# A change to a kernel

A Trainium2 kernel in raw Bass. Each change is traced through the code before it is run; then its result is given, and at the end why.

## The inputs

From the reference program:

~~~python
D_MODEL = 1024
BATCH = 1
SEQ = 1024
DEPTH = 2
DEC_BATCH = 8
DEC_SEQ = 16
PAST_LEN = 128
CHUNK = 64
Q_BLOCK = 128
N_MIXERS = 2
N_MLA = (DEPTH + 1) // 2
N_SB = DEPTH // 2
MLA_HEADS = 8
MLA_NOPE = 128
MLA_ROPE = 64
MLA_V = 128
MLA_Q_LORA = 512
MLA_KV_LORA = 256
MLA_IN = MLA_Q_LORA + MLA_KV_LORA + MLA_ROPE
ROPE_THETA = 10000.0
SB_HEADS = 16
SB_HEAD_DIM = 64
SB_WIDTH = SB_HEADS * SB_HEAD_DIM
D_FF = 4 * D_MODEL
EPS = 1e-6
kernel_name = 'hybrid_mla_stickbreaking_streaming_step'
_drawn_inputs = setup_inputs
def setup_inputs(seed: int = 0) -> dict:
    key = jax.random.key(seed)
    ks = jax.random.split(key, 24)
    f32 = jnp.float32
    def w(k, shape, fan_in):
        return jax.random.normal(k, shape, f32) * (fan_in ** -0.5)
    def gain(k, shape):
        return 1.0 + 0.1 * jax.random.normal(k, shape, f32)
    return {
        'x_prompt': jax.random.normal(ks[0], (BATCH, SEQ, D_MODEL), f32),
        'x_sample': jax.random.normal(ks[1], (DEC_BATCH, DEC_SEQ, D_MODEL), f32),
        'cache_mla_ckv': jax.random.normal(ks[2], (N_MLA, DEC_BATCH, PAST_LEN, MLA_KV_LORA), f32),
        'cache_mla_krope': jax.random.normal(ks[3], (N_MLA, DEC_BATCH, PAST_LEN, MLA_ROPE), f32),
        'cache_sb_k': jax.random.normal(ks[4], (N_SB, DEC_BATCH, PAST_LEN, SB_HEADS, SB_HEAD_DIM), f32),
        'cache_sb_v': jax.random.normal(ks[5], (N_SB, DEC_BATCH, PAST_LEN, SB_HEADS, SB_HEAD_DIM), f32),
        'norm_mix': gain(ks[6], (DEPTH, D_MODEL)),
        'norm_mlp': gain(ks[7], (DEPTH, D_MODEL)),
        'norm_final': gain(ks[8], (D_MODEL,)),
        'mla_w_in': w(ks[9], (N_MLA, D_MODEL, MLA_IN), D_MODEL),
        'mla_g_q': gain(ks[10], (N_MLA, MLA_Q_LORA)),
        'mla_w_qb': w(ks[11], (N_MLA, MLA_Q_LORA, MLA_HEADS * (MLA_NOPE + MLA_ROPE)), MLA_Q_LORA),
        'mla_g_kv': gain(ks[12], (N_MLA, MLA_KV_LORA)),
        'mla_w_kvb': w(ks[13], (N_MLA, MLA_KV_LORA, MLA_HEADS * (MLA_NOPE + MLA_V)), MLA_KV_LORA),
        'mla_w_o': w(ks[14], (N_MLA, MLA_HEADS * MLA_V, D_MODEL), MLA_HEADS * MLA_V),
        'sb_w_in': w(ks[15], (N_SB, D_MODEL, 3 * SB_WIDTH), D_MODEL),
        'sb_w_o': w(ks[16], (N_SB, SB_WIDTH, D_MODEL), SB_WIDTH),
        'mlp_w_up': w(ks[17], (DEPTH, D_MODEL, D_FF), D_MODEL),
        'mlp_w_down': w(ks[18], (DEPTH, D_FF, D_MODEL), D_FF),
    }
def setup_inputs(seed=0):
    import zlib
    import numpy as np
    out = dict(_drawn_inputs(seed))
    spreads = {}
    factors = {'mla_g_q': 3.319}
    for name, (base, spread) in spreads.items():
        noise = np.random.default_rng([zlib.crc32(name.encode()), seed]).standard_normal(out[name].shape)
        drawn = base * np.exp(spread * noise) if base else spread * noise
        out[name] = __import__('jax').numpy.asarray(drawn.astype(out[name].dtype))
    for name, factor in factors.items():
        out[name] = (out[name] * factor).astype(out[name].dtype)
    return out
~~~

## The kernel

This version passes the check below. Parts that the changes do not touch are left out, as marked.

~~~python
from contextlib import ExitStack
import numpy as np
import concourse.bass as bass
from concourse import mybir
F32 = mybir.dt.float32
F32R = mybir.dt.float32r
BF16 = mybir.dt.bfloat16
ACT = mybir.ActivationFunctionType
ALU = mybir.AluOpType
AX = mybir.AxisListType
P = 128
D_MODEL = 1024
KT = D_MODEL // P
SEQ = 1024
DEC_BATCH, DEC_SEQ, PAST = 8, 16, 128
NPT = SEQ // P
# ... lines 17 to 22 left out
SB_HEADS, SB_DIM = 16, 64
# ... lines 24 to 27 left out
MLA_SCALE = float((NOPE + ROPE) ** -0.5)
SB_SCALE = float(SB_DIM ** -0.5)
MASKED = -1e30
KEYS = PAST + DEC_SEQ
GQ = 2 * P
# ... lines 33 to 44 left out
        self.sem, self.credit = nc.alloc_semaphore(name), credit
    def start(self, engine):
        engine.sem_inc(self.sem, self.credit)
    def wait(self, engine, count):
        engine.wait_ge(self.sem, count + self.credit)
def mla_input_stage(nc, io, scratch, raw):
    with nc.cleanup_on_exit(), ExitStack() as ctx:
        def sb(name, shape, dt=F32):
            return ctx.enter_context(nc.sbuf_tensor(name, shape, dt))
# ... lines 54 to 82 left out
        bank = ctx.enter_context(nc.psum_tensor("a_ps", [P, 8, 512], F32))
# ... lines 84 to 101 left out
        def _(sp):
# ... lines 103 to 116 left out
            sp.dma_start(gain_x[:], io["norm_mix"][0:1, :].broadcast_to([P, D_MODEL])).then_inc(s["a_gain"], 16)
# ... lines 118 to 123 left out
            for dst, src in (
                    (gain_q[:], io["mla_g_q"][0:1, :].broadcast_to([P, Q_LORA])),
                    (gain_kv[:], io["mla_g_kv"][0:1, :].broadcast_to([P, KV_LORA])),
# ... lines 127 to 225 left out
        def _(pool):
            pool.memset(half[:], -0.5).then_inc(s["a_half"], 1)
            pool.wait_ge(s["a_half"], 1)
            def inverse_rms(t, kind, n, squared, mean, done):
                pool.wait_ge(s[squared], t + 1)
                pool.tensor_scalar(means[:, t, kind:kind + 1], sums[:, t, kind:kind + 1], 1.0 / n, EPS,
                                   ALU.mult, ALU.add).then_inc(s[mean], 1)
# ... lines 233 to 251 left out
        def _(dve):
            def normalise_x(t):
# ... lines 254 to 256 left out
                dve.scalar_tensor_tensor(out=xn[:], in0=x_in[t % 2][:], scalar=rs[:, t, 0:1],
                                         in1=gain_x[:], op0=ALU.mult, op1=ALU.mult).then_inc(s["a_xn"], 1)
# ... lines 259 to 274 left out
            def rotate(out, parts, src, heads, t, mul_sem, done_sem, waits):
                for sem, v in waits:
                    dve.wait_ge(s[sem], v)
                table = [x[:, t:t + 1, :].rearrange("p o (i c) -> p o i c", i=2).broadcast_to(
                    [P, heads, 2, ROPE // 2]) for x in (cos_t[:], sin_t[:])]
                view = [x.rearrange("p (h i c) -> p h i c", h=heads, i=2) for x in (*parts, src)]
                dve.tensor_tensor(view[0], view[2], table[0], ALU.mult).then_inc(s[mul_sem], 1)
                dve.tensor_tensor(view[1], swap_halves(src, heads), table[1],
                                  ALU.mult).then_inc(s[mul_sem], 1)
                dve.wait_ge(s[mul_sem], 2 * (t + 1))
                twice = [x.rearrange("p (h o c) -> p h o c", h=heads, o=1).broadcast_to(
                    [P, heads, 2, ROPE]) for x in parts]
                dve.tensor_tensor(out.rearrange("p (h i c) -> p h i c", h=heads, i=2), *twice,
                                  ALU.add).then_inc(s[done_sem], 1)
# ... lines 289 to 306 left out
            for t in range(NT + 2):
# ... lines 308 to 311 left out
                if t < NT:
# ... lines 313 to 315 left out
                    dve.scalar_tensor_tensor(out=cq[:], in0=a1, scalar=rs[:, t, 1:2], in1=gain_q[:],
                                             op0=ALU.mult, op1=ALU.mult).then_inc(s["a_cq"], 1)
# ... lines 318 to 321 left out
                if t < NT:
# ... lines 323 to 326 left out
                    dve.scalar_tensor_tensor(out=ckv[t % 2][:], in0=a2[:, 0:KV_LORA],
                                             scalar=rs[:, t, 2:3], in1=gain_kv[:],
                                             op0=ALU.mult, op1=ALU.mult).then_inc(s["a_ckv"], 1)
# ... lines 330 to 408 left out
def score_columns(q):
    used = (q + 1) * P
    keys = max(used, 2 * P)
    first = P if keys == 640 else 0
    chunks, at = [], first
    while at < first + keys:
        end = min(512 * (at // 512 + 1), first + keys)
        chunks.append((at, end - at, at - first))
        at = end
    return first, chunks, used
# ... lines 419 to 424 left out
STEPS = 2 * NPT
# ... lines 426 to 436 left out
def mla_attention_stage(nc, io, scratch, raw):
# ... lines 438 to 443 left out
    with nc.cleanup_on_exit(), ExitStack() as ctx:
        def sb(name, shape, dt=F32):
            return ctx.enter_context(nc.sbuf_tensor(name, shape, dt))
# ... lines 447 to 450 left out
        kn = [sb(f"b_kn{s}", [P, 2, SEQ], F32R) for s in "hl"]
        v = [sb(f"b_v{s}", [P, NPT, 2 * VDIM], F32R) for s in "hl"]
        qr = sb("b_qr", [P, 2, SEQ], F32R)
        prob = [sb(f"b_p{u}", [P, SEQ]) for u in range(3)]
        pt = [[sb(f"b_pt{u}{s}", [P, NPT, GQ], F32R) for s in "hl"] for u in range(2)]
        o_st = [sb(f"b_o{u}", [P, GQ]) for u in range(2)]
        stat = sb("b_stat", [P, STEPS, 4])
        bank = ctx.enter_context(nc.psum_tensor("b_ps", [P, 8, 512], F32))
        score = [bank[:, 2 * u:2 * u + 2, :].rearrange("p b c -> p (b c)") for u in range(2)]
        cqT, ckvT, krT, ident = io["cqT"], io["ckvT"], io["krT"], io["ident"]
        def signal(name, credit=0):
            return Signal(nc, name, credit)
# ... lines 463 to 485 left out
        def _(sp):
            def load_weights(i):
                load_raw_weights(sp, io, raw, i, wq_in.sem, wkv_in.sem)
            def load_rotary(i):
                sp.dma_start(f32(qr[:]), scratch["qr"][bass.ds(2 * i, 2), :, 0:SEQ].rearrange(
                    "h p c -> p h c")).then_inc(qr_in.sem, 16)
            def store(i, g):
                o_done.wait(sp, i * GROUPS + g + 1)
                cols = slice((g % 4) * GQ, (g % 4 + 1) * GQ)
# ... lines 495 to 520 left out
        def _(act):
# ... lines 522 to 543 left out
            def body(i, last):
                def exponential(n):
                    first, _, used = score_columns(n % NPT)
# ... lines 547 to 549 left out
                    act.activation(prob[n % 3][:, 0:used], score[n % 2][:, first:first + used], ACT.Exp,
                                   bias=stat[:, n, 1:2], scale=MLA_SCALE,
# ... lines 552 to 562 left out
                def output(g):
                    pv_done.wait(act, GROUPS * i + g + 1)
                    o_out[g % 2].wait(act, 16 * (GROUPS // 2 * i + g // 2))
                    act.copy(o_st[g % 2][:], bank[:, 7, 0:GQ]).then_inc(o_done.sem, 1)
# ... lines 567 to 589 left out
        def _(dve):
# ... lines 591 to 617 left out
            def body(i, last):
                def maximum(n):
                    first, _, used = score_columns(n % NPT)
                    s_done.wait(dve, STEPS * i + n + 1)
                    exp_done.wait(dve, STEPS * i + n - 1)
                    dve.tensor_reduce(stat[:, n, 0:1], score[n % 2][:, first:first + used], AX.X, ALU.max,
                                      negate=True).then_inc(nmax.sem, 1)
                    nmax.wait(dve, STEPS * i + n + 1)
                    dve.tensor_scalar(stat[:, n, 1:2], stat[:, n, 0:1], MLA_SCALE, None,
                                      ALU.mult).then_inc(nbias.sem, 1)
                def normalise(n):
                    used = (n % NPT + 1) * P
# ... lines 630 to 632 left out
                    dve.tensor_scalar(prob[n % 3][:, 0:used], prob[n % 3][:, 0:used], stat[:, n, 3:4], None,
                                      ALU.mult).then_inc(normed.sem, 1)
# ... lines 635 to 667 left out
        def _(pe):
            proj.start(pe)
            pv_done.start(pe)
            def project(i, n, first=False):
                if n < 4 and not first:
# ... lines 673 to 686 left out
                else:
                    for j in range(2):
                        t = 2 * (n - Q_TASKS - K_TASKS) + j
                        for k in range(CT):
                            last = product(pe, ps[:, j * GQ:(j + 1) * GQ],
# ... lines 692 to 694 left out
            def body(i, is_last):
                def scores(n):
# ... lines 697 to 699 left out
                    first, chunks, used = score_columns(q)
                    for at, width, key in chunks:
                        out = score[n % 2][:, at:at + width]
# ... lines 703 to 707 left out
                    end = first + used
                    last = pe.matmul(score[n % 2][:, end - P:end], io["ident16"][:], io["chunk_mask"][:],
# ... lines 710 to 720 left out
                def values(g):
# ... lines 722 to 725 left out
                    for k, slot in order:
                        last = product(pe, bank[:, 7, 0:GQ],
# ... lines 728 to 757 left out
def mla_sample_stage(nc, io, scratch):
    assert (PAST + DEC_SEQ - 1) // CHUNK <= PAST // CHUNK
    with nc.cleanup_on_exit(), ExitStack() as ctx:
        def sb(name, shape, dt=F32):
            return ctx.enter_context(nc.sbuf_tensor(name, shape, dt))
        def signal(name, credit=0):
            return Signal(nc, name, credit)
# ... lines 765 to 778 left out
        bank = ctx.enter_context(nc.psum_tensor("c_ps", [P, 8, 512], F32))
        q_smp, ckvT, krT, ident = io["q_smp"], io["ckvT"], io["krT"], io["ident"]
        SMP = slice(SEQ, TOK)
# ... lines 782 to 808 left out
        def _(act):
# ... lines 810 to 824 left out
            def exponential(b):
# ... lines 826 to 828 left out
                act.activation(prob[b % 2][:], bank[:, 2 + b % 2, 0:KEYS], ACT.Exp, bias=stat[:, b, 1:2],
                               scale=MLA_SCALE, accum_out=stat[:, b, 2:3]).then_inc(exp_done.sem, 1)
# ... lines 831 to 857 left out
        def _(dve):
# ... lines 859 to 861 left out
            def new_keys(b):
                cols = slice(SEQ + b * DEC_SEQ, SEQ + (b + 1) * DEC_SEQ)
                if b >= 2:
                    s_done.wait(dve, b - 1)
                dve.tensor_tensor(keysT[b % 2][:, 0:CT, PAST:KEYS], f32(ckvT[0][:, :, cols]),
                                  f32(ckvT[1][:, :, cols]), ALU.add).then_inc(kt_new.sem, 1)
                dve.tensor_tensor(keysT[b % 2][:, CT, PAST:KEYS], f32(krT[0][:, cols]),
                                  f32(krT[1][:, cols]), ALU.add).then_inc(kt_new.sem, 1)
            def softmax(b):
# ... lines 871 to 874 left out
                dve.tensor_scalar(stat[:, b, 1:2], stat[:, b, 0:1], MLA_SCALE, None,
                                  ALU.mult).then_inc(nbias.sem, 1)
# ... lines 877 to 879 left out
                dve.tensor_scalar(prob[b % 2][:], prob[b % 2][:], stat[:, b, 3:4], None,
                                  ALU.mult).then_inc(normed.sem, 1)
# ... lines 882 to 963 left out
class NormToFeatures:
    def __init__(self, nc, ctx, name, x, gain, xn, junk, h_t, bank, ident):
        self.x, self.gain, self.xn, self.junk, self.h_t, self.bank = x, gain, xn, junk, h_t, bank
        self.ident = ident
        self.stat = ctx.enter_context(nc.sbuf_tensor(f"{name}_stat", [P, NT, 3], F32))
        self.half = ctx.enter_context(nc.sbuf_tensor(f"{name}_half", [P, 1], F32))
# ... lines 970 to 979 left out
    def pool_inverse_rms(self, pool, t):
        self.squared.wait(pool, t + 1)
        pool.tensor_scalar(self.stat[:, t, 1:2], self.stat[:, t, 0:1], 1.0 / D_MODEL, EPS,
                           ALU.mult, ALU.add).then_inc(self.mean.sem, 1)
# ... lines 984 to 986 left out
    def dve_scale(self, dve, t, stored=None):
# ... lines 988 to 992 left out
        dve.scalar_tensor_tensor(out=self.xn[t % 2][:], in0=self.x[:, t, :], scalar=self.stat[:, t, 2:3],
                                 in1=self.gain[:], op0=ALU.mult, op1=ALU.mult).then_inc(self.normed.sem, 1)
# ... lines 995 to 1021 left out
def output_and_mlp_stage(nc, io, scratch, layer, w_o, load_x, tokens, next_gain):
# ... lines 1023 to 1031 left out
    with nc.cleanup_on_exit(), ExitStack() as ctx:
        name = f"m{layer}"
        def sb(n, shape, dt=F32, stack=ctx):
            return stack.enter_context(nc.sbuf_tensor(f"{name}_{n}", shape, dt))
        def signal(n, credit=0):
            return Signal(nc, f"{name}_{n}", credit)
# ... lines 1038 to 1061 left out
        bank = ctx.enter_context(nc.psum_tensor(f"{name}_ps", [P, 8, 512], F32))
# ... lines 1063 to 1073 left out
        added = signal("add", 3)
# ... lines 1075 to 1080 left out
        def _(sp):
# ... lines 1082 to 1095 left out
            sp.dma_start(gain[:], io["norm_mlp"][layer:layer + 1, :].broadcast_to([P, D_MODEL])).then_inc(
# ... lines 1097 to 1105 left out
            def body(c, last):
# ... lines 1107 to 1114 left out
                sp.dma_start(gain_2[:], next_gain.broadcast_to([P, D_MODEL])).then_inc(gain_in.sem, 16)
# ... lines 1116 to 1207 left out
        def _(dve):
# ... lines 1209 to 1211 left out
            def add(t, half, count):
# ... lines 1213 to 1215 left out
                dve.tensor_tensor(x[:, t, cols], bank[:, 4 + n % 3, :], x[:, t, cols], ALU.add).then_inc(
# ... lines 1217 to 1229 left out
            for t in range(NT + 2):
                if load_x and t in (0, X_FIRST, NPT):
                    x_in[(0, X_FIRST, NPT).index(t)].wait(dve, 16)
                if t < NT:
                    for half in range(HALVES):
                        add(t, half, 0)
# ... lines 1236 to 1241 left out
            def body(c, last):
                for n in range(12):
# ... lines 1244 to 1247 left out
                    dve.tensor_tensor(sq[n % 2][:], relu[n % 2][:], relu[n % 2][:], ALU.mult).then_inc(
# ... lines 1249 to 1255 left out
                for t in range(NT + 2 if last else NT):
                    if t < NT:
                        for half in range(HALVES):
                            add(t, half, DOWN + DOWN * c)
# ... lines 1260 to 1316 left out
        def sb(name, shape, dt=F32):
            return ctx.enter_context(nc.sbuf_tensor(name, shape, dt))
        def signal(name, credit=0):
            return Signal(nc, name, credit)
# ... lines 1321 to 1327 left out
        bank = ctx.enter_context(nc.psum_tensor("d_ps", [P, 8, 512], F32))
# ... lines 1329 to 1383 left out
                act.copy(stage[n % 3][:], bank[:, 4 + n % 4, :]).then_inc(copied.sem, 1)
        def weights_rest(engine, n):
            w_hi.wait(engine, n + 1)
            raw, hi, lo = w[n % (2 * PIECES)]
            engine.tensor_tensor(lo[:], raw[:], f32(hi[:]), ALU.subtract).then_inc(w_lo[n % 2].sem, 1)
        @block.gpsimd
        def _(pool):
            for n in range(1, N, 2):
                weights_rest(pool, n)
        @block.vector
        def _(dve):
            for n in range(0, N, 2):
                weights_rest(dve, n)
        @block.tensor
        def _(pe):
            for n in range(TASKS):
                g, t = n // NT, n % NT
                if n >= 4:
                    copied.wait(pe, n - 3)
                for k in range(KT):
                    if t == 0 and k % 2 == 0:
                        piece = g * PIECES + k // 2
                        w_lo[piece % 2].wait(pe, piece // 2 + 1)
                    _, *piece = w[(g % 2) * PIECES + k // 2]
                    last = product(pe, bank[:, 4 + n % 4, :], [h[:, k, t * P:(t + 1) * P] for h in h_t],
                                   [m[:, k % 2, :] for m in piece], k == 0, k == KT - 1)
                last.then_inc(done.sem, 1)
class SbSchedule:
    PAIRS = SB_HEADS // 2
    PAIR_STEPS = 2 * NPT
    STEPS = 2 * PAIR_STEPS
    PREPARE_TASKS = [(kind, a, 4 * half, 4) for kind in range(2) for a in range(2) for half in range(2)]
    PREPARE_TASKS[-1:] = [(1, 1, 4, 2), (1, 1, 6, 2)]
    PREPARE = len(PREPARE_TASKS)
    PREPARE_AT = (0, 1, 2, 4, 5, 6, 8, 9, 10)
    VALUES_AT = 4
    UNITS, GROUPS = STEPS // 2, STEPS // 4
    AHEAD = 3
    VALUES_LAG = 1
    OUTPUT_LAG = 2
    @staticmethod
    def where(n):
        m = n % SbSchedule.PAIR_STEPS
        return n // SbSchedule.PAIR_STEPS % 2, m // 2 % 2, 2 * (m // 4) + m % 2
    @classmethod
    def tasks(cls, n, last):
        pair, _, q = cls.where(n)
        out = [("weights", t) for t in transpose_tasks(q)]
        m = n % cls.PAIR_STEPS
        if m in cls.PREPARE_AT and not (last and pair == 1):
            out.append(("prepare", cls.PREPARE_AT.index(m)))
        return out
    @classmethod
    def before(cls, n, last=False):
        return sum(len(cls.tasks(m, last)) for m in range(n))
def raw_heads(nc, ctx, name):
    return [ctx.enter_context(nc.sbuf_tensor(f"{name}_raw_{x}", [P, NPT, 2, n, SB_DIM], F32))
            for x, n in (("q", 2), ("k", 2), ("v", 1))]
RAW_LOADS = 4, 4, 1
def load_raw_heads(sp, io, scratch, raw, kind, p, done):
    rows = (scratch["q"][0:SEQ, :], *(io[f"new_p_sb_{x}"][0, 0].rearrange("s h c -> s (h c)") for x in "kv"))[kind]
    if kind == 2:
        sp.dma_start(raw[2][:].rearrange("p t a o c -> p t (a o c)"), rows.rearrange("(t p) n -> p t n", p=P)[
            :, :, bass.ds(p * 2 * SB_DIM, 2 * SB_DIM)]).then_inc(done, 16)
        return
    src = rows.rearrange("(t p) (h c) -> p t h c", p=P, h=SB_HEADS)
    for a in range(2):
        for twice in range(2):
            sp.dma_start(raw[kind][:, :, a, twice, :], src[:, :, 2 * p + a, :]).then_inc(done, 16)
def sb_attention_stage(nc, io, scratch, raw):
    S = SbSchedule
    BODIES = S.PAIRS // 2
    TASKS = S.before(S.STEPS)
    with nc.cleanup_on_exit(), ExitStack() as ctx:
        def sb(name, shape, dt=F32):
            return ctx.enter_context(nc.sbuf_tensor(name, shape, dt))
        def signal(name, credit=0):
            return Signal(nc, name, credit)
        q_st = [sb(f"e_q{u}", [P, 2, SEQ], F32R) for u in range(2)]
        k_tt = [[sb(f"e_k{u}{s}", [P, 2, SEQ], F32R) for s in "hl"] for u in range(2)]
        v = [[sb(f"e_v{u}{s}", [P, NPT, 3 * SB_DIM], F32R) for s in "hl"] for u in range(2)]
        raw_heads(nc, ctx, "e")
        v_raw = raw[2][:, :, :, 0, :]
        keep = [sb(f"e_u{u}", [P, SEQ]) for u in range(2)]
        take = [sb(f"e_b{u}", [P, SEQ]) for u in range(4)]
# ... lines 1469 to 1476 stand in the diff
        arrived = [*raw_in, v_in]
        s_done = signal("e_s")
        kept, taken = signal("e_kept", 2), signal("e_taken", 2)
        scanned, weighted = signal("e_scan", 2), signal("e_weighted", 2)
        t_done, t_hi, t_lo = signal("e_t"), signal("e_t_hi"), signal("e_t_lo", 3)
        pv_done, o_done = signal("e_pv", 2), signal("e_o", 1)
        const_done = signal("e_const")
        o_out = [signal(f"e_o_out{u}", 16) for u in range(2)]
        def task_bank(m):
            return bank[:, 4 + m % 3, :]
        def operand(pair, index):
            kind, a, tile, tiles = S.PREPARE_TASKS[index]
            cols = slice(tile * P, (tile + tiles) * P)
            if kind == 0:
                q = q_st[pair][:, a, cols]
                return q, q[SB_DIM:P, :], slice(SB_DIM, P)
            hi, lo = (k[:, a, cols] for k in k_tt[pair])
            return hi, lo, slice(0, P)
        def bodies(engine, body):
            with engine.Fori(0, BODIES - 1) as i:
                body(i, False)
            body(BODIES - 1, True)
        block = ctx.enter_context(nc.Block())
        @block.sync
        def _(sp):
            def load_queries_keys(p):
                for kind in range(2):
                    load_raw_heads(sp, io, scratch, raw, kind, p, raw_in[kind].sem)
            def load_values(p):
                load_raw_heads(sp, io, scratch, raw, 2, p, v_in.sem)
            def store(i, g):
                o_done.wait(sp, S.GROUPS * i + g + 1)
                cols = slice((g % 4) * GQ, (g % 4 + 1) * GQ)
                sp.dma_start(scratch["oT"][2 * i + g // 4, :, cols], o_st[g % 2][:]).then_inc(
                    o_out[g % 2].sem, 16)
            def body(i, last):
                for pair in range(2):
                    for g in range(4):
                        store(i, 4 * pair + g)
                        if g == 1 and not last:
                            v_lo.wait(sp, 2 * i + pair + 2)
                            load_values(2 * i + pair + 2)
                        if g == 2 and not last:
                            t_done.wait(sp, S.PREPARE + TASKS * i + S.before(
                                pair * S.PAIR_STEPS + S.PREPARE_AT[-1] + 1))
                            load_queries_keys(2 * i + pair + 2)
            for x in o_out:
                x.start(sp)
            for x, loads in zip(arrived, RAW_LOADS):
                sp.sem_inc(x.sem, 16 * loads)
            t_done.wait(sp, S.PREPARE)
            load_queries_keys(1)
            v_lo.wait(sp, 1)
            load_values(1)
            bodies(sp, body)
            for x in o_out:
                x.wait(sp, 16 * BODIES * S.GROUPS // 2)
        @block.scalar
        def _(act):
            kept.start(act)
            taken.start(act)
            o_done.start(act)
            def weights(i, n, last=False):
                first, _, used = score_columns(S.where(n)[2])
                z = score[n % 2][:, first:first + used]
                s_done.wait(act, S.STEPS * i + n + 1)
                scanned.wait(act, S.STEPS * i + n - 1)
                act.activation(keep[n % 2][:, 0:used], z, ACT.Sigmoid, scale=-SB_SCALE).then_inc(kept.sem, 1)
                if n >= 4:
                    t_done.wait(act, S.PREPARE + TASKS * i + S.before(n - 3, last))
                act.activation(take[n % 4][:, 0:used], z, ACT.Sigmoid, scale=SB_SCALE).then_inc(taken.sem, 1)
            def prepare_hi(pair, index, m):
                hi = operand(pair, index)[0]
                act.copy(hi, task_bank(m)[:, 0:hi.shape[1]]).then_inc(t_hi.sem, 1)
            def values_hi(p, pair):
                v_in.wait(act, 16 * (p + 1))
                pv_done.wait(act, S.UNITS // 2 * (p - 1))
                act.copy(v[pair][0][:].rearrange("p t (b c) -> p t b c", b=3)[:, :, ::2, :],
                         v_raw).then_inc(v_hi.sem, 1)
            def transposed_hi(i, n, last):
                unit, at = n // 2, (n % 2) * P
                for j, (kind, task) in enumerate(S.tasks(n, last)):
                    m = S.before(n, last) + j
                    t_done.wait(act, S.PREPARE + TASKS * i + m + 1)
                    if kind == "prepare":
                        prepare_hi(1 - S.where(n)[0], task, m)
                        continue
                    pv_done.wait(act, S.UNITS * i + unit - 1)
                    s0 = task[0][1]
                    act.copy(pt[unit % 2][0][:, s0:s0 + len(task), at:at + P],
                             task_bank(m)[:, 0:len(task) * P].rearrange("p (s c) -> p s c", c=P)).then_inc(
                                 t_hi.sem, 1)
            def output(i, g):
                pv_done.wait(act, S.UNITS * i + 2 * g + 2)
                o_out[g % 2].wait(act, 16 * (S.GROUPS // 2 * i + g // 2))
                act.copy(o_st[g % 2][:], bank[:, 7, 0:GQ]).then_inc(o_done.sem, 1)
            def step(i, n, last):
                if not (last and n + S.AHEAD >= S.STEPS):
                    weights(i, n + S.AHEAD, last)
                pair, m = S.where(n)[0], n % S.PAIR_STEPS
                if m == S.VALUES_AT and not (last and pair == 1):
                    values_hi(2 * i + pair + 1, 1 - pair)
            def body(i, last):
                for n in range(S.STEPS):
                    m = n + S.OUTPUT_LAG
                    if not (last and m >= S.STEPS):
                        step(i, m, last)
                    if n % 4 == 3:
                        output(i, n // 4)
                    if not (last and m >= S.STEPS):
                        transposed_hi(i, m, last)
            for m in range(S.PREPARE):
                t_done.wait(act, m + 1)
                prepare_hi(0, m, m)
            v_in.wait(act, 16)
            const_done.wait(act, 4)
            act.copy(v[0][0][:].rearrange("p t (b c) -> p t b c", b=3)[:, :, ::2, :],
                     v_raw).then_inc(v_hi.sem, 1)
            for n in range(S.AHEAD):
                weights(0, n)
            for n in range(S.OUTPUT_LAG):
                step(0, n, False)
                transposed_hi(0, n, False)
            bodies(act, body)
        @block.gpsimd
        def _(pool):
            weighted.start(pool)
            def weigh(i, n):
                used = (S.where(n)[2] + 1) * P
                scanned.wait(pool, S.STEPS * i + n + 1)
                taken.wait(pool, S.STEPS * i + n + 1)
                b = take[n % 4][:, 0:used]
                pool.tensor_tensor(b, b, rest[n % 2][:, SEQ - used + 1:SEQ + 1], ALU.mult).then_inc(
                    weighted.sem, 1)
            def body(i, last):
                for n in range(S.STEPS):
                    if not (last and n + S.AHEAD >= S.STEPS):
                        weigh(i, n + S.AHEAD)
            for n in range(S.AHEAD):
                weigh(0, n)
            bodies(pool, body)
        @block.vector
        def _(dve):
            scanned.start(dve)
            t_lo.start(dve)
            for x in (*v[0], *v[1]):
                dve.memset(f32(x[:, :, SB_DIM:2 * SB_DIM]), 0.0).then_inc(const_done.sem, 1)
            for x in (*pt[0], *pt[1]):
# ... lines 1625 to 1638 stand in the diff
                dve.tensor_tensor(lo, task_bank(m)[rows, 0:hi.shape[1]], f32(hi[rows, :]), ALU.subtract).then_inc(
                    t_lo.sem, 1)
            def values_lo(p, pair):
                v_hi.wait(dve, p + 1)
                hi, lo = (x[:].rearrange("p t (b c) -> p t b c", b=3)[:, :, ::2, :] for x in v[pair])
                dve.tensor_tensor(lo, v_raw, f32(hi), ALU.subtract).then_inc(v_lo.sem, 1)
            def transposed_lo(i, n, last):
                unit, at = n // 2, (n % 2) * P
                for j, (kind, task) in enumerate(S.tasks(n, last)):
                    m = S.before(n, last) + j
                    t_hi.wait(dve, S.PREPARE + TASKS * i + m + 1)
                    if kind == "prepare":
                        prepare_lo(1 - S.where(n)[0], task, m)
                        continue
                    s0 = task[0][1]
                    hi, lo = (x[:, s0:s0 + len(task), at:at + P] for x in pt[unit % 2])
                    dve.tensor_tensor(lo, task_bank(m)[:, 0:len(task) * P].rearrange(
                        "p (s c) -> p s c", c=P), f32(hi), ALU.subtract).then_inc(t_lo.sem, 1)
            def body(i, last):
                for n in range(S.STEPS):
                    if not (last and n + S.AHEAD >= S.STEPS):
                        scan(i, n + S.AHEAD)
                    pair, m = S.where(n)[0], n % S.PAIR_STEPS
                    if m == S.VALUES_AT and not (last and pair == 1):
                        values_lo(2 * i + pair + 1, 1 - pair)
                    transposed_lo(i, n, last)
            for m in range(S.PREPARE):
                t_hi.wait(dve, m + 1)
                prepare_lo(0, m, m)
            values_lo(0, 0)
            for n in range(S.AHEAD):
                scan(0, n)
            bodies(dve, body)
        @block.tensor
        def _(pe):
            pv_done.start(pe)
            ident = io["ident"]
            def scores(i, n):
                pair, a, q = S.where(n)
                if n % S.PAIR_STEPS == 0:
                    last_task = S.before((n - S.PAIR_STEPS) + S.PREPARE_AT[-1] + 1) if n else 0
                    t_lo.wait(pe, S.PREPARE + TASKS * i + last_task)
                taken.wait(pe, S.STEPS * i + n - 1)
                first, chunks, used = score_columns(q)
                for at, width, key in chunks:
                    for k in k_tt[pair]:
                        pe.matmul(score[n % 2][:, at:at + width], q_st[pair][:, a, q * P:(q + 1) * P],
                                  k[:, a, key:key + width], start=k is k_tt[pair][0],
                                  stop=k is k_tt[pair][1] and key + width < used)
                end = first + used
                pe.matmul(score[n % 2][:, end - P:end], io["ident16"][:], io["causal_mask"][:, 0:P],
                          start=False, stop=True).then_inc(s_done.sem, 1)
            def prepare(p, index, m):
                kind, a, tile, tiles = S.PREPARE_TASKS[index]
                raw_in[kind].wait(pe, 64 * (p + 1))
                for c in range(tiles):
                    last = pe.transpose(task_bank(m)[:, c * P:(c + 1) * P],
                                        raw[kind][:, tile + c, a, :, :].rearrange("p i c -> p (i c)"),
                                        ident[:])
                last.then_inc(t_done.sem, 1)
            def transposes(i, n, last):
                weighted.wait(pe, S.STEPS * i + n + 1)
                for j, (kind, task) in enumerate(S.tasks(n, last)):
                    m = S.before(n, last) + j
                    t_lo.wait(pe, S.PREPARE + TASKS * i + m - 2)
                    if kind == "prepare":
                        prepare(2 * i + n // S.PAIR_STEPS + 1, task, m)
                        continue
                    for c, (k, _) in enumerate(task):
                        t = pe.transpose(task_bank(m)[:, c * P:(c + 1) * P],
                                         take[n % 4][:, k * P:(k + 1) * P], ident[:])
                    t.then_inc(t_done.sem, 1)
            def values(i, unit, last):
                g, a, pair = unit // 2, unit % 2, unit // (S.UNITS // 2)
                last_q = 2 * (g % 4) + 1
                t_lo.wait(pe, S.PREPARE + TASKS * i + S.before(2 * unit + 2, last))
                if unit % (S.UNITS // 2) == 0:
                    v_lo.wait(pe, 2 * i + pair + 1)
                if a == 0:
                    o_done.wait(pe, S.GROUPS * i + g)
                order = [(last_q, 0)] + [(k, k + 1) for k in range(last_q)]
                for k, slot in order:
                    done = product(pe, bank[:, 7, 0:GQ],
                                   [x[:, k, a * SB_DIM:a * SB_DIM + P] for x in v[pair]],
                                   [x[:, slot, :] for x in pt[unit % 2]], a == 0 and k == last_q,
                                   a == 1 and k == last_q - 1)
                done.then_inc(pv_done.sem, 1)
            def step(i, n, last):
                if not (last and n + S.AHEAD + 1 >= S.STEPS):
                    scores(i, n + S.AHEAD + 1)
                if not (last and n >= S.STEPS):
                    transposes(i, n, last)
            def body(i, last):
                for n in range(S.STEPS):
                    step(i, n + S.VALUES_LAG, last)
                    if n % 2 == 1:
                        values(i, n // 2, last)
            const_done.wait(pe, 11)
            for m in range(S.PREPARE):
                if m >= 3:
                    t_lo.wait(pe, m - 2)
                prepare(0, m, m)
            for n in range(S.AHEAD + 1):
                scores(0, n)
            for n in range(S.VALUES_LAG):
                step(0, n, False)
            bodies(pe, body)
def sb_sample_stage(nc, io, scratch):
    PAIRS = SB_HEADS // 2
    HALF = PAIRS // 2
    STEPS = 2 * DEC_BATCH
    ROWS = 2 * DEC_SEQ
    with nc.cleanup_on_exit(), ExitStack() as ctx:
        def sb(name, shape, dt=F32):
            return ctx.enter_context(nc.sbuf_tensor(name, shape, dt))
        def signal(name, credit=0):
            return Signal(nc, name, credit)
        q_tok = sb("f_q_tok", [P, PAIRS, P])
        k_tok = sb("f_k_tok", [P, PAIRS, P])
        cache_k = sb("f_ck", [P, DEC_BATCH, PAIRS, P])
        cache_v = sb("f_cv", [P, DEC_BATCH, PAIRS, P])
        new_v = sb("f_nv", [DEC_SEQ, DEC_BATCH, PAIRS, P])
        q_z = sb("f_qz", [P, DEC_BATCH, PAIRS, P])
        new_kT = sb("f_nkT", [P, PAIRS, P])
        keysT = [sb(f"f_kT{u}", [P, PAIRS, KEYS]) for u in range(2)]
        keep = [sb(f"f_u{u}", [P, KEYS]) for u in range(2)]
        take = [sb(f"f_b{u}", [P, KEYS]) for u in range(2)]
        rest = [sb(f"f_r{u}", [P, KEYS + 1]) for u in range(2)]
        wT = [sb(f"f_wT{u}", [P, 2, P]) for u in range(2)]
        o_all = sb("f_o", [P, PAIRS, P])
        zero = sb("f_zero", [P, 1])
        bank = ctx.enter_context(nc.psum_tensor("f_ps", [P, 8, 512], F32))
        SMP = slice(SEQ, TOK)
        tok_in, new_v_in = signal("f_tok"), signal("f_nv_in")
        cache_in = [signal(f"f_c{b}") for b in range(DEC_BATCH)]
        zeroed, const_done = signal("f_zeroed"), signal("f_const")
        qt_done, q_out, nk_out = signal("f_qt"), signal("f_qo"), signal("f_nko")
        kt_done, kt_past, kt_new = signal("f_kt"), signal("f_ktp"), signal("f_ktn")
        s_done, kept, taken = signal("f_s"), signal("f_kept"), signal("f_taken")
        scanned, weighted = signal("f_scan"), signal("f_weighted")
# ... lines 1779 to 1801 left out
        def _(act):
# ... lines 1803 to 1818 left out
            def sigmoids(n):
                z = bank[:, 2 + n % 2, 0:KEYS]
                s_done.wait(act, n + 1)
                if n >= 2:
                    scanned.wait(act, n - 1)
                    t_done.wait(act, n - 1)
                act.activation(keep[n % 2][:], z, ACT.Sigmoid, scale=-SB_SCALE).then_inc(kept.sem, 1)
                act.activation(take[n % 2][:], z, ACT.Sigmoid, scale=SB_SCALE).then_inc(taken.sem, 1)
# ... lines 1827 to 1840 left out
        def _(dve):
            dve.memset(q_z[:, DEC_BATCH // 2:], 0.0).then_inc(zeroed.sem, 1)
            for x in rest:
                dve.memset(x[:, KEYS:KEYS + 1], 1.0).then_inc(const_done.sem, 1)
            dve.memset(zero[:], 0.0).then_inc(const_done.sem, 1)
            const_done.wait(dve, 3)
# ... lines 1847 to 1866 left out
            for n in range(STEPS):
# ... lines 1868 to 1870 left out
                kept.wait(dve, n + 1)
                if n >= 2:
                    weighted.wait(dve, n - 1)
                dve.tensor_tensor_scan(rest[n % 2][:, 0:KEYS][:, ::-1], keep[n % 2][:][:, ::-1],
                                       zero[:].broadcast_to([P, KEYS]), 1.0, ALU.mult, ALU.add).then_inc(
                                           scanned.sem, 1)
                scanned.wait(dve, n + 1)
                taken.wait(dve, n + 1)
                dve.tensor_tensor(take[n % 2][:], take[n % 2][:], rest[n % 2][:, 1:KEYS + 1],
                                  ALU.mult).then_inc(weighted.sem, 1)
# ... lines 1881 to 1884 left out
        def _(pe):
# ... lines 1886 to 1904 left out
            def scores(n):
# ... lines 1906 to 1908 left out
                if n >= 2:
                    taken.wait(pe, n - 1)
# ... lines 1911 to 1949 left out
def build(nc, io):
    with ExitStack() as ctx:
        def sb(name, shape, dt=F32):
            return ctx.enter_context(nc.sbuf_tensor(name, shape, dt))
# ... lines 1954 to 1972 left out
        with ExitStack() as first:
            tokens = tokens_split(nc, first, "h0")
# ... lines 1975 to 1986 left out
_OUTS = [("y_prompt", (1, SEQ, D_MODEL)), ("y_sample", (DEC_BATCH, DEC_SEQ, D_MODEL)),
         ("new_p_ckv", (1, 1, SEQ, KV_LORA)), ("new_p_krope", (1, 1, SEQ, ROPE)),
         ("new_p_sb_k", (1, 1, SEQ, SB_HEADS, SB_DIM)), ("new_p_sb_v", (1, 1, SEQ, SB_HEADS, SB_DIM)),
# ... lines 1990 to 1992 left out
def shape_constants():
# ... lines 1994 to 1996 left out
    pos[SEQ:] = PAST + np.arange(P) % DEC_SEQ
# ... lines 1998 to 2000 left out
        both = np.concatenate([a, b], axis=1).reshape(NT, P, 2 * half)
# ... lines 2002 to 2004 left out
    new = np.where(np.arange(DEC_SEQ)[None, :] < q % DEC_SEQ, 0.0, MASKED)
    return {
        "cos_dram": by_tile(cos, cos), "sin_dram": by_tile(-sin, sin),
        "ident_dram": np.eye(P, dtype=np.float32), "ident16_dram": np.eye(P).astype(bf),
        "chunk_mask_dram": np.where(k // CHUNK <= q // CHUNK, 0.0, MASKED).astype(bf),
        "causal_mask_dram": np.concatenate([np.where(k < q, 0.0, MASKED), new], axis=1).astype(bf),
# ... lines 2011 to 2026 left out
~~~

## The check

Each version is built for the chip and then run in the instruction-level simulator with its race detector on. The run must end, and the outputs must be finite and agree with the reference within bounds. A version can fail by a data race, a semaphore race, a deadlock, NaN or inf, wrong values, a read of memory that it has not written, or a refusal by the build. The simulator fills memory that was never written with NaN and refuses most reads of bytes that still belong to an earlier tile.

## Change 1, to the kernel above

~~~diff
--- before.py
+++ after.py
@@ -1469,8 +1469,8 @@
         rest = [sb(f"e_r{u}", [P, SEQ + 1]) for u in range(2)]
         pt = [[sb(f"e_pt{u}{s}", [P, NPT, GQ], F32R) for s in "hl"] for u in range(2)]
         o_st = [sb(f"e_o{u}", [P, GQ]) for u in range(2)]
-        zero = sb("e_zero", [P, 1])
         bank = ctx.enter_context(nc.psum_tensor("e_ps", [P, 8, 512], F32))
+        zero = bank[:, 7, GQ:GQ + 1]
         score = [bank[:, 2 * u:2 * u + 2, :].rearrange("p b c -> p (b c)") for u in range(2)]
         raw_in = [signal(f"e_{x}_in") for x in "qk"]
         v_in, v_hi, v_lo = (signal(f"e_v_{x}") for x in ("in", "hi", "lo"))
@@ -1625,14 +1625,14 @@
                 dve.memset(f32(x[:, 0, 0:P]), 0.0).then_inc(const_done.sem, 1)
             for x in rest:
                 dve.memset(x[:, SEQ:SEQ + 1], 1.0).then_inc(const_done.sem, 1)
-            dve.memset(zero[:], 0.0).then_inc(const_done.sem, 1)
+            dve.memset(zero, 0.0).then_inc(const_done.sem, 1)
             const_done.wait(dve, 11)
             def scan(i, n):
                 used = (S.where(n)[2] + 1) * P
                 kept.wait(dve, S.STEPS * i + n + 1)
                 weighted.wait(dve, S.STEPS * i + n - 1)
                 dve.tensor_tensor_scan(rest[n % 2][:, SEQ - used:SEQ][:, ::-1], keep[n % 2][:, 0:used][:, ::-1],
-                                       zero[:].broadcast_to([P, used]), 1.0, ALU.mult, ALU.add).then_inc(
+                                       zero.broadcast_to([P, used]), 1.0, ALU.mult, ALU.add).then_inc(
                                            scanned.sem, 1)
             def prepare_lo(pair, index, m):
                 hi, lo, rows = operand(pair, index)
~~~

### Trace

1. Hunk by hunk.
   - Hunk 1 drops the SBUF tensor `e_zero` ([P, 1]) and defines `zero = bank[:, 7, GQ:GQ + 1]`. That is PSUM bank 7, fp32 column 256, on all 128 partitions.
   - Hunk 2 changes the memset target to that column. `const_done` still counts it.
   - Hunk 3 makes `tensor_tensor_scan` read `zero.broadcast_to([P, used])` from bank 7. No semaphore is added or removed.

2. Shape and legality. `bank` is [P, 8, 512], so integer index 7 leaves [P, 1], which broadcasts to [P, used]. Column 256 starts at byte 1024 of the 2048-byte bank, which is aligned to fp32. The Vector engine may write 4-byte dtypes to PSUM, and it may take one tensor input from there. In the scan, `keep[n % 2]` and `rest[n % 2]` are SBUF tensors, so `zero` is the only PSUM input. Nothing here calls for a refusal.

3. Is the column written before its first read? `dve.memset(zero, 0.0)` is the eleventh increment: 4 from `v`, 4 from `pt`, 2 from `rest` and 1 from `zero`. `const_done.wait(dve, 11)` precedes every scan, and `const_done.wait(pe, 11)` precedes every PE instruction of the stage except its credit. The initial write is closed on both engines.

4. Does anything overwrite column 256? `values` writes `bank[:, 7, 0:GQ]`, columns 0 to 255, and `output` reads the same columns. Scores use banks 0 to 3, and `task_bank(m)` gives banks 4 to 6. A matmul with start set clears has_written bits across the whole bank, but the Trainium skill's PSUM page says the data stays. The scan therefore still finds 0.0, and neither NaN nor a wrong addend follows from the bytes alone.

5. Disjoint columns do not settle the access. The PSUM page says TensorE writing and VectorE reading one bank and quadrant at the same time is a collision, even at disjoint columns. Both accesses span all four quadrants. The question becomes whether semaphores separate the scans from `values`.

6. First trip, i = 0, unit 0.
   - PE runs `step(0, 1)`, then at body n = 1 `step(0, 2)`, then `values(0, 0)`. That step issues `scores(0, 6)`; `scores(0, 5)` was issued at n = 0.
   - `values(0, 0)` waits `t_lo.wait(pe, S.PREPARE + TASKS * i + S.before(2 * unit + 2, last))`, here 9 + before(2). The last increment of that count comes from `transposed_lo(0, 1)`.
   - DVE at body n = 1 does `scan(0, 4)` and `transposed_lo(0, 1)`, then at n = 2 goes straight to `scan(0, 5)`. The increment releasing the matmuls thus comes just before this scan on DVE.

7. Do the waits of `scan(0, 5)` hold it behind `values(0, 0)`? `kept.wait(dve, S.STEPS * i + n + 1)` needs 6 keep activations. The sixth needs `scores(0, 5)`, which PE issued before `values(0, 0)`. `weighted.wait(dve, ... n - 1)` needs 4 weighings, numbers 0 to 3, which depend on scans 0 to 3. The activation's `scanned.wait(act, ... n - 1)` needs 4 scans. None names `pv_done`. In the other direction, `values(0, 0)` waits for `t_lo`, `v_lo` and `o_done`, not for scan 5. The pair is unordered.

8. Middle trip, unit 4. `values(0, 4)` follows `transposed_lo(0, 9)`, while DVE proceeds to `scan(0, 13)`. Its scores were issued at PE n = 8, before the values at n = 9. `transposed_hi` does wait for `pv_done`, but for unit 5 it asks for count 4, meaning units 0 to 3; unit 4 stays open. `scan(0, 14)` is open likewise. `scan(0, 15)` needs scores issued after `values(0, 4)`, and matmuls complete in order, so that one is ordered.

9. Last trip. In the last body the scan stops when n + 3 reaches 32, so scan 31 runs at DVE n = 28, after `transposed_lo(27)`. That is exactly what releases `values` unit 13. Its scores were issued at PE n = 26, before those values at n = 27. The overlap persists to the end.

10. ACT also touches the bank through `act.copy(o_st[g % 2][:], bank[:, 7, 0:GQ])`. It waits for `pv_done` and `o_out`, with no wait on `scanned` to separate it from the current scan. For group 0 it follows unit 1, while `scan(0, 7)` may be streaming. ACT reads against DVE reads also collide by the same page.

11. Deadlock and semaphore counts are untouched: no wait or increment moved, and the memset still supplies the eleventh `const_done`.

12. Weighing. The values remain zero and the operands look legal, so the fault is the unordered sharing of bank 7. The first such PE/DVE pair is `values(0, 0)` against `scan(0, 5)`, and later units repeat it. The forecast is a PSUM bank conflict reported as a data race; the remaining doubt is whether disjoint columns are flagged.

Verdict before the run: it fails with a data race (chance of passing: 9 in 100).

### Result

The version failed with a data race.

~~~text
PsumBankConflict: PSUM bank conflict (core 0): PE WRITE(e_ps) and the earlier DVE READ(e_ps) both use PSUM bank 7, partitions 0-31, and nothing orders them: the earlier instruction is DVE instruction #1083 and engine PE is only synchronized with DVE instructions through #1082.
Prior Instruction I-11284 : DVE TensorScalarPtr wait:S[e_weighted]>=R[DVE_tmp_11248] out=[dt.float32@e_r1_set+1023:[[1025, 128], [-1, 512]]] in=[dt.float32@e_u1_set+511:[[1024, 128], [-1, 512]], 1, dt.float32@e_ps_set+3840:[[4096, 128], [0, 512]]] op0=AluOpType.mult reverse0=False op1=AluOpType.add reverse1=False apply_transpose=False is_tensor_scalar_addr=False is_scalar_tensor_tensor=True is_tensor_tensor_scan=True negate_second_output=False  update:S[e_scan]++1
Current Instruction I-12043 :  PE Matmult wait:S[e_o]>=R[PE_tmp_12040] out=[dt.float32@e_ps_set+3584:[[4096, 128], [1, 256]]] in=[dt.float32r@e_pt0h_set:[[2048, 128], [1, 256]], dt.float32r@e_v0h_set+192:[[1536, 128], [1, 128]]] start_tensor_calc=True stop_tensor_calc=False tile_size=(128, 128) tile_position=(0, 0) 
~~~

## Trying a fix

Step 7 found it: PE's 256-column `values` matmul (I-12043) and DVE's 512-key `scan` reading offset 3840 (I-11284, #1083) share bank 7, with PE synchronized only through #1082. Scans must wait for `pv_done` and, for step 10's ACT copy, `o_done`; the zero column then stays in PSUM.

~~~diff
--- before.py
+++ after.py
@@ -1658,4 +1658,6 @@
                 for n in range(S.STEPS):
                     if not (last and n + S.AHEAD >= S.STEPS):
+                        pv_done.wait(dve, S.UNITS * i + n // 2)
+                        o_done.wait(dve, S.GROUPS * i + n // 4)
                         scan(i, n + S.AHEAD)
                     pair, m = S.where(n)[0], n % S.PAIR_STEPS
~~~

Before `scan(2u + 5)` DVE now waits for `values(u)`, and before `scan(4g + 7)` for `output(g)`; `t_lo` already orders earlier scans before those accesses. Counts carry across bodies. The new risk is deadlock, but `values(u)` needs only `transposed_lo(2u + 1)` and `output(g)`, on DVE, at most scans through 4g + 6 and `transposed_lo(4g + 3)`, provided a step has at most three tasks, which rests on the left-out `transpose_tasks`. Reading the bank inside an open accumulation group is a smaller doubt. Chance of passing: 84 in 100.

The patched version passed the check.

The pass confirms that the added waits end the conflict and do not deadlock; it does not test the `o_done` line alone, and the patched version was not run on a chip. The patch cures the fault and keeps the zero in PSUM. It gives up the overlap of `scan(2u + 5)` with `values(u)`, and of `scan(4g + 7)` with `output(g)`. Another place is SBUF, where `v` already holds zero columns.

In the forecast, "`values(u)` needs only `transposed_lo(2u + 1)`" is false: it also waits for `o_done` when `a == 0` and for `v_lo` at a pair's first unit. The three-task limit was a guess at left-out lines.

## Why change 1 failed

The rule that decides the case, from the PSUM page, counts a conflict by bank and quadrant, not by column. Before the change, `zero = sb("e_zero", [P, 1])` kept the scan out of PSUM, so its missing order against `values` and `output` did no harm.

The same page says the hardware neither arbitrates nor stalls: overlapping accesses raise `PSUM_COLLISION`, status 1004. A chip would be harmed when they overlap; what the repeated zero would read as is not run.

The trace in hindsight. Steps 6 and 7 decided it, and they hold: the increment that releases the matmuls comes just before the scan, and no wait of that scan stands behind them.

The result settles the doubt in step 12: disjoint columns of one bank are flagged.

Step 10's second fault was not reported: the check stopped at the earlier pair, and whether it flags two reads is not shown here. The patched version orders that pair too, through the scan's wait on `o_done`. No deciding step rested on left-out lines.

To carry over. When a constant moves from SBUF into spare columns of a PSUM bank, list every engine that uses that bank and find the wait that orders each pair. Different columns in the same bank and quadrant give no protection.
